# A change to a kernel

A Trainium2 kernel in raw Bass. Each change is traced through the code before it is run; then its result is given, and at the end why.

## The inputs

From the reference program:

~~~python
D_MODEL = 1024
BATCH = 1
SEQ = 512
DEPTH = 2
MLA_HEADS = 4
MLA_Q_RANK = 256
MLA_KV_RANK = 128
MLA_NOPE = 64
MLA_ROPE = 32
MLA_V = 64
MLA_Q_BLOCK = 128
SC_WIDTH = 256
SC_KERNEL = 3
CF_WIDTH = 256
CF_KERNEL = 31
GQ_HEADS = 4
GQ_KV_HEADS = 2
GQ_HEAD_DIM = 64
WINDOW = 128
BLOCK = 128
ROPE_THETA = 10000.0
N_EXPERTS = 16
EXPERT_FF = 1024
EC_CAPACITY_FACTOR = 2
LN_EPS = 1e-5
RMS_EPS = 1e-6
DEEPNORM_ALPHA = (2 * DEPTH) ** 0.25
DEEPNORM_BETA = (8 * DEPTH) ** -0.25
NEG_INF = -1e30
IN_SPLITS = (MLA_Q_RANK, MLA_KV_RANK, MLA_ROPE,
             SC_WIDTH, SC_WIDTH, SC_WIDTH,
             CF_WIDTH, CF_WIDTH,
             GQ_HEADS * GQ_HEAD_DIM, GQ_KV_HEADS * GQ_HEAD_DIM, GQ_KV_HEADS * GQ_HEAD_DIM)
D_IN = sum(IN_SPLITS)
D_MIX = MLA_HEADS * MLA_V + SC_WIDTH + CF_WIDTH + GQ_HEADS * GQ_HEAD_DIM
kernel_name = "hybrid_parallel_mla_conv_swa_ecmoe_encoder"
_drawn_inputs = setup_inputs
def setup_inputs(seed: int = 0) -> dict:
    key = jax.random.key(seed)
    ks = jax.random.split(key, 24)
    L = DEPTH
    x = jax.random.normal(ks[0], (BATCH, SEQ, D_MODEL), jnp.float32)
    offset = jax.random.randint(ks[1], (BATCH, 1), 0, 1024, dtype=jnp.int32)
    positions = (offset + jnp.arange(SEQ, dtype=jnp.int32)[None, :]).astype(jnp.int32)
    return {
        "x": x,
        "positions": positions,
        "w_in": _normal(ks[2], (L, D_MODEL, D_IN), D_MODEL ** -0.5),
        "q_norm_g": 1.0 + _normal(ks[3], (L, MLA_Q_RANK), 0.02),
        "w_uq": _normal(ks[4], (L, MLA_Q_RANK, MLA_HEADS * (MLA_NOPE + MLA_ROPE)), MLA_Q_RANK ** -0.5),
        "kv_norm_g": 1.0 + _normal(ks[5], (L, MLA_KV_RANK), 0.02),
        "w_ukv": _normal(ks[6], (L, MLA_KV_RANK, MLA_HEADS * (MLA_NOPE + MLA_V)), MLA_KV_RANK ** -0.5),
        "sconv_w": _normal(ks[7], (L, SC_KERNEL, SC_WIDTH), SC_KERNEL ** -0.5),
        "cconv_w": _normal(ks[8], (L, CF_KERNEL, CF_WIDTH), CF_KERNEL ** -0.5),
        "cconv_b": _normal(ks[9], (L, CF_WIDTH), 0.02),
        "cnorm_g": 1.0 + _normal(ks[10], (L, CF_WIDTH), 0.02),
        "cnorm_b": _normal(ks[11], (L, CF_WIDTH), 0.02),
        "sink": _normal(ks[12], (L, GQ_HEADS), 0.5),
        "w_out": _normal(ks[13], (L, D_MIX, D_MODEL), DEEPNORM_BETA * D_MIX ** -0.5),
        "ln1_g": 1.0 + _normal(ks[14], (L, D_MODEL), 0.02),
        "ln1_b": _normal(ks[15], (L, D_MODEL), 0.02),
        "w_router": _normal(ks[16], (L, D_MODEL, N_EXPERTS), D_MODEL ** -0.5),
        "b_router": _normal(ks[17], (L, N_EXPERTS), 0.01),
        "w_gate": _normal(ks[18], (L, N_EXPERTS, D_MODEL, EXPERT_FF), D_MODEL ** -0.5),
        "w_up": _normal(ks[19], (L, N_EXPERTS, D_MODEL, EXPERT_FF), D_MODEL ** -0.5),
        "w_down": _normal(ks[20], (L, N_EXPERTS, EXPERT_FF, D_MODEL), DEEPNORM_BETA * EXPERT_FF ** -0.5),
        "ln2_g": 1.0 + _normal(ks[21], (L, D_MODEL), 0.02),
        "ln2_b": _normal(ks[22], (L, D_MODEL), 0.02),
    }
def setup_inputs(seed=0):
    import zlib
    import numpy as np
    out = dict(_drawn_inputs(seed))
    spreads = {}
    factors = {'q_norm_g': 8.0,
     'kv_norm_g': 8.0,
     'cconv_b': 8.0,
     'cnorm_g': 8.0,
     'cnorm_b': 8.0,
     'sink': 29.314,
     'b_router': 8.0}
    for name, (base, spread) in spreads.items():
        noise = np.random.default_rng([zlib.crc32(name.encode()), seed]).standard_normal(out[name].shape)
        drawn = base * np.exp(spread * noise) if base else spread * noise
        out[name] = __import__('jax').numpy.asarray(drawn.astype(out[name].dtype))
    for name, factor in factors.items():
        out[name] = (out[name] * factor).astype(out[name].dtype)
    return out
~~~

## The kernel

This version passes the check below. Parts that the changes do not touch are left out, as marked.

~~~python
from contextlib import ExitStack
import concourse.bass as bass
import numpy as np
from concourse import mybir
F32 = mybir.dt.float32
I32 = mybir.dt.int32
I16 = mybir.dt.int16
U32 = mybir.dt.uint32
ALU = mybir.AluOpType
ACT = mybir.ActivationFunctionType
AX_X = mybir.AxisListType.X
P = 128
DEPTH, D, S = 2, 1024, 512
KD = D // P
NT = S // P
MLA_H, NOPE, ROPE, VD = 4, 64, 32, 64
QK = NOPE + ROPE
Q_RANK, KV_RANK = 256, 128
GQ_H, GQ_D = 4, 64
SC_K, CF_K, CF_W = 3, 31, 256
N_EXP, FF, CAP = 16, 1024, 64
PAIRS = N_EXP // 2
LN_EPS, RMS_EPS = 1e-5, 1e-6
ALPHA = (2 * DEPTH) ** 0.25
MLA_SCALE = float(QK) ** -0.5
GQ_SCALE = float(GQ_D) ** -0.5
CF_G, CF_A, SC_C, SC_H, SC_B, KV, GQK, QLAT, GQQ, GQV, KROPE = 0, 2, 4, 6, 8, 10, 11, 12, 14, 16, 17
N_IN = 18
IN_SLOTS = N_IN // 2
RING = 16
SLOT = 2 * FF
WOUT_AT = IN_SLOTS
LN1_AT = WOUT_AT + D // P // 2
MOE_AT = LN1_AT + 2
PAIR_CHUNKS = 3 * KD
LN2_AT = MOE_AT + PAIRS * PAIR_CHUNKS
CHUNKS = LN2_AT + 1
REVS = CHUNKS // RING
BODY_PAIRS = 2
assert CHUNKS % RING == 0 and BODY_PAIRS * PAIR_CHUNKS % RING == 0
PAR = {}
# ... lines 42 to 46 left out
N_PAR = _at
IDENT, ONES, ROT_A, ROT_D, BAND, FREQ = 0, P, 2 * P, 3 * P, 4 * P, 4 * P + 3 * P
N_CONST = FREQ + 1
# ... lines 50 to 52 left out
ROUND = 1.5 * 2.0**23
PI_BELOW = 3.1415925
def bank_uses():
    order = []
# ... lines 57 to 67 left out
    order.append((("var",), 7))
    order += [(("qup", h), 4 + h) for h in range(MLA_H)]
    order += [(("kup", 0), 4), (("kup", 1), 5), (("vup", 0), 6), (("vup", 1), 7)]
    order += [(("rotQ", h), 4 + h) for h in range(MLA_H)] + [(("rotK",), 2)]
    order += [(("YD", 0), 5), (("YD", 1), 6)]
    for i in range(NT * GQ_H):
        order += [(("SD", i), i % 2), (("TD", i), 2 + i % 2)]
    order += [(("YA", 0), 4), (("YA", 1), 7)]
    for i in range(NT * MLA_H):
        order += [(("SA", i), i % 2), (("TA", i), 2 + i % 2)]
    for t in range(NT):
        order += [(("mix", t, n), (2 * t + n) % 4) for n in range(2)]
        order += [(("x1T", t, half), 4 + half) for half in range(2)]
# ... lines 81 to 97 left out
USES, PER_PAIR, PER_LAYER = bank_uses()
def trunk(nc, x_in, positions, w_in, w_uq, w_ukv, w_router, params, w_out, ln1, ln2, w_gate, w_up, w_down,
          consts, iota, out):
    x1_rows = nc.dram_tensor("x1_rows", (S, D), F32, kind="Internal").ap()
    with ExitStack() as ctx:
        def sb(name, shape, dt=F32):
            return ctx.enter_context(nc.sbuf_tensor(name, shape, dt))
        def sem(name):
            return ctx.enter_context(nc.semaphore(name))
# ... lines 107 to 109 left out
        cos_a, sin_a, cos_d, sin_d = (sb(n, [P, S]) for n in ("cos_a", "sin_a", "cos_d", "sin_d"))
# ... lines 111 to 114 left out
        X = sb("X", [P, NT, D])
        work = sb("work", [P, 11 * 1024])
# ... lines 117 to 119 left out
        ident = cst[:, IDENT:IDENT + P]
# ... lines 121 to 125 left out
        def view(flat, at, *shape):
            n = int(np.prod(shape))
            v = flat[:, at:at + n]
            if len(shape) == 2:
                v = v.rearrange("p (a b) -> p a b", b=shape[1])
            return v
        Xf = X[:].rearrange("p t f -> p (t f)")
# ... lines 133 to 135 left out
        gv = view(Xf, 3584, NT, 2 * GQ_D)
        csq = view(Xf, 0, 2, S)
        crs = view(Xf, 0, S)
        pt_a = view(Xf, 0, NT, S)
        pt_d = view(Xf, 0, GQ_H, 3 * P)
        p_d = view(Xf, 2048, GQ_H, 3 * P)
        p_a = view(Xf, 2048, 3, S)
        tmp_d = view(Xf, 2048, 3, S)
        xT = view(work, 0, KD, S)
        Qh = view(work, 0, MLA_H, S)
        Kh = view(work, 2048, MLA_H, S)
        mix = view(work, 4096, 8, S)
        YA, YB, YC, YD = 0, 2, 4, 6
        qlat = view(work, 8192, 2, S)
        V = view(work, 8192, NT, MLA_H * VD)
        kvlat = view(work, 9216, S)
        gq = view(work, 9728, 2, S)
        gk = view(work, 10752, S)
        pt_b = view(work, 9216, NT, S)
        sq_kv, sq_q, r_kv, r_q = mix[:, YA], (mix[:, YA + 1], mix[:, YD]), mix[:, YD + 1], mix[:, YA]
        x1T = view(work, 0, KD, S)
        xs = view(work, 4096, 2, D)
# ... lines 158 to 161 left out
        G = view(work, 10240, S)
# ... lines 163 to 171 left out
        mx, nmx, rs, rinv = (stat[:, 64 + 16 * i:80 + 16 * i] for i in range(4))
# ... lines 173 to 180 left out
        banks = [ctx.enter_context(nc.psum_tensor(f"bank{i}", [P, 512], F32)) for i in range(8)]
# ... lines 182 to 195 left out
        cos_a_done, rope_a_ready = sem("cos_a_done"), sem("rope_a_ready")
        dmax_ready, dexp_done, dp_ready, pvd_done = (
            sem(n) for n in ("dmax_ready", "dexp_done", "dp_ready", "pvd_done"))
        amax_ready, ap_ready, pva_done = sem("amax_ready"), sem("ap_ready"), sem("pva_done")
# ... lines 200 to 208 left out
        passed = {e: sem(f"passed_{e}") for e in ("dve", "act", "pool", "pe")}
        def at(lay, per_layer, n):
            return lay * per_layer + n
        def bank_count(name, lay, more, pair):
            bank, nth = USES[name]
            if isinstance(pair, int) and pair == 0:
                return bank, lay * PER_LAYER[bank] + (nth + more)
            return bank, lay * PER_LAYER[bank] + pair * PER_PAIR[bank] + (nth + more)
        def full(eng, name, lay, pair=0):
            bank, n = bank_count(name, lay, 1, pair)
            eng.wait_ge(bank_full[bank], n)
        def read_out(eng, name, lay, pair=0):
            bank, n = bank_count(name, lay, 2, pair)
            eng.wait_ge(bank_free[bank], n)
        def before(eng, name, lay, pair=0):
            bank, n = bank_count(name, lay, 1, pair)
            eng.wait_ge(bank_free[bank], n)
        def B(name):
            return banks[USES[name][0]]
        def fullsem(name):
            return bank_full[USES[name][0]]
        def freesem(name):
            return bank_free[USES[name][0]]
        class Steps:
            def __init__(self, eng, s):
                self.eng, self.sem, self.n = eng, s, 0
            def did(self, ins):
                ins.then_inc(self.sem, 1)
                self.n += 1
            def wait(self):
                self.eng.wait_ge(self.sem, self.n)
            def restart(self):
                self.eng.drain()
                self.eng.sem_clear(self.sem)
                self.n = 0
# ... lines 244 to 272 left out
        def slot_in(eng, lay, n, body=0):
            slot = n % RING
            less = 1 if slot == LN1_AT + 1 else 0
            count = lay * (16 * (REVS - less)) + 16 * (n // RING + 1 - less)
            if not isinstance(body, int):
                count = count + body * (16 * BODY_PAIRS * PAIR_CHUNKS // RING)
            eng.wait_ge(slot_full[slot], count)
        @block.tensor
        def _(pe):
            mm = nc.tensor.matmul
            def transposed(name, lay, src, n_blocks, pair=0, retire=0):
                before(pe, name, lay, pair)
                for c in range(n_blocks):
                    ins = nc.tensor.transpose(B(name)[:, c * P:(c + 1) * P], src[:, c * P:(c + 1) * P], ident)
                    if c == 0 and retire:
                        ins.then_inc(chunk_free, retire)
                ins.then_inc(fullsem(name), 1)
# ... lines 290 to 293 left out
            with pe.Fori(0, DEPTH) as lay:
# ... lines 295 to 371 left out
                for j in range(2):
                    name = ("vup", j)
                    before(pe, name, lay)
                    for e in range(2):
                        t = 2 * j + e
                        ins = mm(B(name)[:, e * 256:(e + 1) * 256], kvlat[:, t * P:(t + 1) * P],
                                 wkv[:, MLA_H * NOPE:], start=True, stop=True)
                    ins.then_inc(fullsem(name), 1)
                r = slice(NOPE, QK)
                for h in range(MLA_H):
# ... lines 382 to 384 left out
                    pe.sem_inc(passed["pe"], 1)
                    mm(B(name)[r, :], rot_a[r, r], Qh[r, h, :], start=True, stop=True).then_inc(fullsem(name), 1)
                read_out(pe, ("in", KROPE), lay)
                before(pe, ("rotK",), lay)
                pe.sem_inc(passed["pe"], 1)
                mm(B(("rotK",))[r, :], rot_a[r, r], Kh[r, 0, :], start=True, stop=True).then_inc(fullsem(("rotK",)), 1)
                def window(n):
                    return max(n - 1, 0), min(n + 2, NT)
                def d_scores(i):
                    n, h = divmod(i, GQ_H)
                    lo, hi = window(n)
                    rows = slice(64 * (h // 2), 64 * (h // 2) + 64)
                    before(pe, ("SD", i), lay)
                    mm(B(("SD", i))[:, 0:(hi - lo) * P], gq[rows, h % 2, n * P:(n + 1) * P],
                       gk[rows, lo * P:hi * P], start=True, stop=True).then_inc(fullsem(("SD", i)), 1)
                def d_values(n, j):
                    lo, hi = window(n)
                    if n == 0:
                        before(pe, ("YD", j), lay)
                    for e in range(2):
                        read_out(pe, ("TD", n * GQ_H + 2 * j + e), lay)
                    for kb in range(hi - lo):
                        for e in range(2):
                            h = 2 * j + e
                            ins = mm(B(("YD", j))[64 * e:64 * e + 64, n * P:(n + 1) * P],
                                     gv[:, lo + kb, 64 * j:64 * j + 64], pt_d[:, h, kb * P:(kb + 1) * P],
                                     start=(kb == 0), stop=(kb == hi - lo - 1))
                    ins.then_inc(pvd_done if n < NT - 1 else fullsem(("YD", j)), 1)
                pe.wait_ge(rope_d_ready, at(lay, 3, 3))
                read_out(pe, ("in", GQV), lay)
                d_scores(0)
                d_scores(1)
                for i in range(NT * GQ_H):
                    n, h = divmod(i, GQ_H)
                    lo, hi = window(n)
                    pe.wait_ge(dp_ready, at(lay, NT * GQ_H, i + 1))
                    before(pe, ("TD", i), lay)
                    for kb in range(hi - lo):
                        ins = nc.tensor.transpose(B(("TD", i))[:, kb * P:(kb + 1) * P],
                                                  p_d[:, h, kb * P:(kb + 1) * P], ident)
                    ins.then_inc(fullsem(("TD", i)), 1)
                    if i + 2 < NT * GQ_H:
                        d_scores(i + 2)
                    if h % 2 == 0 and i > 0:
                        d_values((i - 1) // GQ_H, (i - 1) % GQ_H // 2)
                def a_scores(i):
                    h, t = divmod(i, NT)
                    before(pe, ("SA", i), lay)
                    mm(B(("SA", i))[:, :], Qh[0:QK, h, t * P:(t + 1) * P], Kh[0:QK, h, :], start=True, stop=True)\
                        .then_inc(fullsem(("SA", i)), 1)
                def a_values(h):
                    pt = (pt_a, pt_b)[h % 2]
                    j, e = divmod(h, 2)
                    if h == 0:
                        read_out(pe, ("vup", 0), lay)
                        read_out(pe, ("vup", 1), lay)
                    read_out(pe, ("TA", 4 * h + 2), lay)
                    read_out(pe, ("TA", 4 * h + 3), lay)
                    if e == 0:
                        before(pe, ("YA", j), lay)
                    for k in range(NT):
                        ins = mm(B(("YA", j))[64 * e:64 * e + 64, :], V[:, k, h * VD:(h + 1) * VD], pt[:, k],
                                 start=(k == 0), stop=(k == NT - 1))
                    if e == 0:
                        ins.then_inc(pva_done, 1)
                    else:
                        ins.then_inc(fullsem(("YA", j)), 1)
                pe.wait_ge(rope_a_ready, at(lay, 5, 5))
                for h in range(MLA_H // 2):
                    read_out(pe, ("kup", h), lay)
                a_scores(0)
                d_values(NT - 1, 1)
                a_scores(1)
                for i in range(NT * MLA_H):
                    h, t = divmod(i, NT)
                    pe.wait_ge(ap_ready, at(lay, NT * MLA_H, i + 1))
                    before(pe, ("TA", i), lay)
                    for k in range(NT):
                        ins = nc.tensor.transpose(B(("TA", i))[:, k * P:(k + 1) * P],
                                                  p_a[:, i % 3, k * P:(k + 1) * P], ident)
                    ins.then_inc(fullsem(("TA", i)), 1)
                    if i + 2 < NT * MLA_H:
                        a_scores(i + 2)
                    if t == 0 and h > 0:
                        a_values(h - 1)
                a_values(MLA_H - 1)
                def router(t):
                    for half in range(2):
                        read_out(pe, ("x1T", t, half), lay)
                    for k in range(KD):
                        ins = mm(B(("logits",))[:, t * N_EXP:(t + 1) * N_EXP], x1T[:, k, t * P:(t + 1) * P],
                                 wr[:, k, :], start=(k == 0), stop=(k == KD - 1))
                    return ins
                def x1_turned(t, retire=0):
                    pe.wait_ge(x1_ready, at(lay, NT, t + 1))
                    for half in range(2):
                        transposed(("x1T", t, half), lay, X[:, t, half * 512:half * 512 + 512], 4,
                                   retire=retire if half == 0 else 0)
# ... lines 483 to 489 left out
                for t in range(NT):
                    for n in range(2):
                        name = ("mix", t, n)
                        before(pe, name, lay)
                        for k in (4, 5, 2, 3, 6, 7, 0, 1):
# ... lines 495 to 497 left out
                            ins = mm(B(name)[:, :], mix[:, k, t * P:(t + 1) * P], w[:, k % 2, n * 512:(n + 1) * 512],
                                     start=(k == 4), stop=(k == 1))
                        ins.then_inc(fullsem(name), 1)
                    if t >= 2:
                        x1_turned(t - 2, retire=4 if t == NT - 1 else 0)
# ... lines 503 to 505 left out
                x1_turned(3, retire=2)
                router(3).then_inc(fullsem(("logits",)), 1)
                pe.wait_ge(aff_ready, at(lay, 1, 1))
                before(pe, ("affT",), lay)
# ... lines 510 to 583 left out
        def _(v):
            step = Steps(v, dve_step)
            did, wait = step.did, step.wait
            def hold(s, n):
                v.wait_ge(s, n)
                v.sem_inc(passed["dve"], 1)
# ... lines 590 to 624 left out
            def layer_norm(lay, t, gains, second, last):
                k = 4 * second + t
                for c in range(2):
                    did(nc.vector.bn_stats(bn[:, t, 6 * c:6 * c + 6], X[:, t, c * 512:(c + 1) * 512]))
                wait()
                nc.vector.bn_aggr(mv[:, t, :], bn[:, t, :]).then_inc(var_ready, 1)
            def layer_norm_mid(lay, t, second):
                k = 4 * second + t
                v.wait_ge(rstd_ready, at(lay, 2 * NT, k + 1))
                nc.vector.tensor_scalar(nmr[:, t:t + 1], mv[:, t, 0:1], rstd[:, t:t + 1], -1.0,
                                        ALU.mult, ALU.mult).then_inc(nmr_ready, 1)
            def layer_norm_end(lay, t, gains, second, done):
                k = 4 * second + t
                v.wait_ge(gained, at(lay, 2 * NT, k + 1))
                nc.vector.tensor_tensor(X[:, t], X[:, t], gains[:, D:2 * D], ALU.add).then_inc(done, 1)
            with v.Fori(0, DEPTH) as lay:
# ... lines 641 to 718 left out
                for j in range(2):
                    did(nc.vector.tensor_tensor(mix[:, YC + j], mix[:, YC + j], crs, ALU.mult))
                wait()
                for j in range(2):
                    nc.vector.tensor_scalar(mix[:, YC + j], mix[:, YC + j], halfgb[:, j:j + 1], halfgb[:, 2 + j:3 + j],
                                            ALU.mult, ALU.add).then_inc(z_ready, 1)
                v.wait_ge(th_ready, at(lay, 2, 2))
                for j in range(2):
                    nc.vector.scalar_tensor_tensor(out=mix[:, YC + j], in0=csq[:, j], scalar=1.0, in1=mix[:, YC + j],
                                                   op0=ALU.add, op1=ALU.mult).then_inc(yc_ready, 1)
                def d_width(n):
                    return (0 if n > 0 else P), ((min(n + 2, NT) - max(n - 1, 0)) * P)
                def d_max(i):
                    n, h = divmod(i, GQ_H)
                    off, w = d_width(n)
                    if i >= GQ_H:
                        full(v, ("TD", i - GQ_H), lay)
                        v.sem_inc(passed["dve"], 1)
                    full(v, ("SD", i), lay)
                    v.sem_inc(passed["dve"], 1)
                    ins = nc.vector.tensor_tensor_reduce(p_d[:, h, 0:w], B(("SD", i))[:, 0:w], band[:, off:off + w],
                                                         1.0, -3.0e38, ALU.add, ALU.max, mx[:, i:i + 1])
                    ins.then_inc(freesem(("SD", i)), 1)
                    read_out(v, ("SD", i), lay)
                    c = PAR["sink"] + h
                    nc.vector.tensor_scalar(nmx[:, i:i + 1], mx[:, i:i + 1], par[:, c:c + 1], -1.0,
                                            ALU.max, ALU.mult).then_inc(dmax_ready, 1)
                def d_norm(i):
                    n, h = divmod(i, GQ_H)
                    off, w = d_width(n)
                    v.wait_ge(dexp_done, at(lay, NT * GQ_H, i + 1))
                    did(nc.vector.tensor_tensor(rs[:, i:i + 1], rs[:, i:i + 1], snk[:, i:i + 1], ALU.add))
                    wait()
                    did(nc.vector.reciprocal(rinv[:, i:i + 1], rs[:, i:i + 1]))
                    wait()
                    nc.vector.tensor_scalar(p_d[:, h, 0:w], p_d[:, h, 0:w], rinv[:, i:i + 1], None, ALU.mult)\
                        .then_inc(dp_ready, 1)
                hold(rope_d_ready, at(lay, 3, 3))
                d_max(0)
                for i in range(NT * GQ_H):
                    if i + 1 < NT * GQ_H:
                        d_max(i + 1)
                    d_norm(i)
                    if i < MLA_H + 1:
                        r = slice(NOPE, QK)
                        tmp = mix[r, YA + i % 2]
                        if i == 0:
                            hold(cos_a_done, at(lay, 2, 1))
                            full(v, ("rotK",), lay)
                            nc.vector.tensor_tensor(tmp, B(("rotK",))[r, :], sin_a[r, :], ALU.mult)\
                                .then_inc(freesem(("rotK",)), 1)
                            read_out(v, ("rotK",), lay)
                            for h in (1, 2, 3, 0):
                                ins = nc.vector.tensor_tensor(Kh[r, h, :], Kh[r, 0, :], tmp, ALU.add)
                            ins.then_inc(rope_a_ready, 1)
                        else:
                            if i == 1:
                                hold(cos_a_done, at(lay, 2, 2))
                            name = ("rotQ", i - 1)
                            full(v, name, lay)
                            nc.vector.tensor_tensor(tmp, B(name)[r, :], sin_a[r, :], ALU.mult).then_inc(freesem(name), 1)
                            read_out(v, name, lay)
                            nc.vector.tensor_tensor(Qh[r, i - 1, :], Qh[r, i - 1, :], tmp, ALU.add)\
                                .then_inc(rope_a_ready, 1)
                def a_max(i):
                    full(v, ("SA", i), lay)
                    v.sem_inc(passed["dve"], 1)
                    nc.vector.tensor_reduce(nmx[:, i:i + 1], B(("SA", i))[:, :], AX_X, ALU.max, negate=True)\
                        .then_inc(amax_ready, 1)
                def a_norm(i):
                    read_out(v, ("SA", i), lay)
                    did(nc.vector.reciprocal(rinv[:, i:i + 1], rs[:, i:i + 1]))
                    wait()
                    nc.vector.tensor_scalar(p_a[:, i % 3], p_a[:, i % 3], rinv[:, i:i + 1], None, ALU.mult)\
                        .then_inc(ap_ready, 1)
                a_max(0)
                for i in range(NT * MLA_H):
                    if i + 1 < NT * MLA_H:
                        a_max(i + 1)
                    a_norm(i)
                    if i == 1:
                        for j in range(2):
                            full(v, ("YD", j), lay)
                            nc.vector.tensor_copy(mix[:, YD + j], B(("YD", j))[:, :]).then_inc(freesem(("YD", j)), 1)
                for j in range(2):
                    full(v, ("YA", j), lay)
                    nc.vector.tensor_copy(mix[:, YA + j], B(("YA", j))[:, :]).then_inc(freesem(("YA", j)), 1)
                ln1_gb = ring[:, LN1_AT]
                hold(x_back, at(lay, 16, 16))
# ... lines 808 to 829 left out
                br = par[:, PAR["b_router"]:PAR["b_router"] + N_EXP].unsqueeze(1).broadcast_to([P, NT, N_EXP])
                nc.vector.tensor_tensor(lg, lgp, br, ALU.add).then_inc(freesem(("logits",)), 1)
                read_out(v, ("logits",), lay)
                v.sem_inc(passed["dve"], 1)
                did(nc.vector.tensor_reduce(lmax, lg, AX_X, ALU.max))
                wait()
                nc.vector.tensor_tensor(lg, lg, lmax.unsqueeze(2).broadcast_to([P, NT, N_EXP]), ALU.subtract)\
                    .then_inc(lsub_ready, 1)
# ... lines 838 to 912 left out
        def _(ac):
# ... lines 914 to 929 left out
            with ac.Fori(0, DEPTH) as lay:
# ... lines 931 to 943 left out
                def copy_out(name, dst, src=None, scale=1.0, frees=True):
                    full(ac, name, lay)
                    ins = act(dst, B(name)[:, :] if src is None else src, ACT.Copy, scale=scale)
                    if frees:
                        ins.then_inc(freesem(name), 1)
                    return ins
# ... lines 950 to 967 left out
                def inverse_root(name, dst, n, eps):
                    full(ac, name, lay)
                    act(dst, B(name)[:, :], ACT.Ln, scale=1.0 / n, bias=eps).then_inc(freesem(name), 1)
                    read_out(ac, name, lay)
                    act(dst, dst, ACT.Exp, scale=-0.5).then_inc(rnorm_ready, 1)
# ... lines 973 to 975 left out
                for j in range(2):
                    read_out(ac, ("mean",), lay)
                    act(csq[:, j], mix[:, YC + j], ACT.Square).then_inc(csq_ready, 1)
                inverse_root(("ssq", 1), r_q, Q_RANK, c_rms)
                copy_out(("in", GQV), gv[:].rearrange("p t f -> p (t f)"))
# ... lines 981 to 985 left out
                for j in range(2):
                    ac.wait_ge(z_ready, at(lay, 2, 2))
                    act(csq[:, j], mix[:, YC + j], ACT.Tanh).then_inc(th_ready, 1)
                for j in range(2):
                    for e in range(2):
                        copy_out(("kup", j), Kh[0:NOPE, 2 * j + e, :], B(("kup", j))[64 * e:64 * e + 64, :],
                                 frees=(e == 1))
                for j in range(2):
                    copy_out(("vup", j), V[:, 2 * j:2 * j + 2, :].rearrange("p t f -> p (t f)"))
                def d_exp(i):
                    n, h = divmod(i, GQ_H)
                    w = (min(n + 2, NT) - max(n - 1, 0)) * P
                    ac.wait_ge(dmax_ready, at(lay, NT * GQ_H, i + 1))
                    did(act(p_d[:, h, 0:w], p_d[:, h, 0:w], ACT.Exp, bias=nmx[:, i:i + 1], accum_out=rs[:, i:i + 1]))
                    c = PAR["sink"] + h
                    wait()
                    act(snk[:, i:i + 1], par[:, c:c + 1], ACT.Exp, bias=nmx[:, i:i + 1]).then_inc(dexp_done, 1)
                def d_turned(i):
                    n, h = divmod(i, GQ_H)
                    w = (min(n + 2, NT) - max(n - 1, 0)) * P
                    if i == 0:
                        ac.wait_ge(yc_ready, at(lay, 2, 2))
                        ac.wait_ge(yb_ready, at(lay, 2, 2))
                    if n > 0:
                        ac.wait_ge(pvd_done, at(lay, 2 * (NT - 1), 2 * (n - 1) + h // 2 + 1))
                    full(ac, ("TD", i), lay)
                    act(pt_d[:, h, 0:w], B(("TD", i))[:, 0:w], ACT.Copy).then_inc(freesem(("TD", i)), 1)
                d_exp(0)
                for i in range(NT * GQ_H):
                    if i + 1 < NT * GQ_H:
                        d_exp(i + 1)
                    d_turned(i)
                def a_exp(i):
                    if i < 3:
                        full(ac, ("TD", NT * GQ_H - 1), lay)
                    else:
                        full(ac, ("TA", i - 3), lay)
                    ac.wait_ge(amax_ready, at(lay, NT * MLA_H, i + 1))
                    act(p_a[:, i % 3], B(("SA", i))[:, :], ACT.Exp, bias=nmx[:, i:i + 1],
                        accum_out=rs[:, i:i + 1]).then_inc(freesem(("SA", i)), 1)
                def a_turned(i):
                    h, t = divmod(i, NT)
                    pt = (pt_a, pt_b)[h % 2]
                    if i == 0:
                        full(ac, ("YD", 0), lay)
                        full(ac, ("YD", 1), lay)
                    if h == 2:
                        ac.wait_ge(pva_done, at(lay, 2, 1))
                    if h == 3:
                        full(ac, ("YA", 0), lay)
                    full(ac, ("TA", i), lay)
                    act(pt[:, :, t * P:(t + 1) * P], B(("TA", i))[:, :].rearrange("p (c f) -> p c f", c=NT), ACT.Copy)\
                        .then_inc(freesem(("TA", i)), 1)
                a_exp(0)
                for i in range(NT * MLA_H):
                    if i + 1 < NT * MLA_H:
                        a_exp(i + 1)
                    a_turned(i)
                full(ac, ("YA", 1), lay)
                ac.dma_start(X[:], out.rearrange("(t p) f -> p t f", p=P)).then_inc(x_back, 16)
                def normalize(t, second):
                    k = 4 * second + t
                    ac.wait_ge(nmr_ready, at(lay, 2 * NT, k + 1))
                    act(X[:, t], X[:, t], ACT.Identity, scale=rstd[:, t:t + 1], bias=nmr[:, t:t + 1])\
                        .then_inc(normed, 1)
                def x1_turned(t):
                    ac.wait_ge(x1_ready, at(lay, NT, t + 1))
                    ac.dma_start(x1_rows[t * P:(t + 1) * P], X[:, t]).then_inc(x1_stored, 16)
                    for half in range(2):
                        name = ("x1T", t, half)
                        full(ac, name, lay)
                        act(x1T[:, 4 * half:4 * half + 4, t * P:(t + 1) * P],
                            B(name)[:, :].rearrange("p (c f) -> p c f", c=4), ACT.Copy).then_inc(freesem(name), 1)
                normalize(0, 0)
                normalize(1, 0)
# ... lines 1061 to 1065 left out
                ac.wait_ge(lsub_ready, at(lay, 1, 1))
                act(aff, aff, ACT.Exp).then_inc(lexp_done, 1)
                nc.scalar.preload_act_table(ACT.Silu)
                ac.wait_ge(x1_stored, at(lay, 16 * NT, 16 * NT))
                for t in range(NT):
                    act(X[:, t], X[:, t], ACT.Copy, scale=ALPHA).then_inc(y_init, 1)
                with ac.Fori(0, PAIRS // BODY_PAIRS) as body:
                    for b in range(BODY_PAIRS):
                        pair = body * BODY_PAIRS + b
                        def quarter_copies(kind, dst):
                            for half in range(2):
                                full(ac, (kind, half), lay, pair)
                                act(dst[:, 4 * half:4 * half + 4, :].rearrange("p c f -> p (c f)"),
                                    B((kind, half))[:, :], ACT.Copy).then_inc(freesem((kind, half)), 1)
                        quarter_copies("xsT", xsT)
                        for n in range(2):
# ... lines 1082 to 1100 left out
            def hold(s, n):
                g.wait_ge(s, n)
                g.sem_inc(passed["pool"], 1)
            g.wait_ge(small_ready, 1)
            g.wait_ge(trig_ready, 2)
            def inverse_deviation(lay, t, second):
                hold(var_ready, at(lay, 2 * NT, 4 * second + t + 1))
                did(nc.gpsimd.tensor_scalar(rstd[:, t:t + 1], mv[:, t, 1:2], LN_EPS, None, ALU.add))
                wait()
                tt(rstd[:, t:t + 1], rstd[:, t:t + 1], half_neg, ALU.pow).then_inc(rstd_ready, 1)
            def apply_gain(lay, t, gains, second):
                hold(normed, at(lay, 2 * NT, 4 * second + t + 1))
                tt(X[:, t], X[:, t], gains[:, 0:D], ALU.mult).then_inc(gained, 1)
# ... lines 1114 to 1130 left out
                hold(fullsem(("rotK",)), bank_count(("rotK",), lay, 1, 0)[1])
                tt(Kh[r, 0, :], Kh[r, 0, :], cos_a[r, :], ALU.mult).then_inc(cos_a_done, 1)
                for h in range(MLA_H):
                    hold(fullsem(("rotQ", h)), bank_count(("rotQ", h), lay, 1, 0)[1])
# ... lines 1135 to 1146 left out
                def gather(b, pair, count):
                    nc.gpsimd.tensor_copy(cur[:, b:b + 1], slot_i[:, bass.ds(pair, 1)]).then_inc(cur_ready, 1)
                    hold(cur_ready, count)
                    nc.gpsimd.indirect_dma_start(xs[:, b, :], None, x1_rows,
                                                 bass.IndirectOffsetOnAxis(ap=cur[:, b:b + 1], axis=0))\
                        .then_inc(xs_full[b], 16)
# ... lines 1153 to 1171 left out
    for at, block in ((ROT_A, ROPE), (ROT_D, GQ_D)):
# ... lines 1173 to 1185 left out
    q_lat, kv, k_rope, sc_b, sc_c, sc_h, cf_a, cf_g, gq_q, gq_k, gq_v = (
        np.arange(e - n, e) for e, n in zip(ends, sizes))
    gq_q = gq_q.reshape(GQ_H, GQ_D)[[0, 2, 1, 3]].ravel()
    order = np.concatenate([cf_g, cf_a, sc_c, sc_h, sc_b, kv, gq_k, q_lat, gq_q, gq_v, k_rope])
# ... lines 1190 to 1193 left out
    def on_partitions(v):
        n = v.shape[-1] // P
        return v.reshape(DEPTH, -1, n, P).transpose(0, 3, 2, 1).reshape(DEPTH, P, -1)
    def every(v):
        return np.broadcast_to(v[:, None, :], (DEPTH, P, v.shape[-1]))
# ... lines 1199 to 1208 left out
def kernel(**inputs):
    import concourse.bacc as bacc
    from concourse.bass_utils import run_bass_kernel_spmd
    nc = bacc.Bacc("TRN2", target_bir_lowering=False, num_devices=1)
    arrays = {k: np.ascontiguousarray(v) for k, v in lay_out({k: np.asarray(v) for k, v in inputs.items()}).items()}
    aps = {k: nc.dram_tensor(k, v.shape, mybir.dt.from_np(v.dtype), kind="ExternalInput").ap()
           for k, v in arrays.items()}
    out = nc.dram_tensor("out", (S, D), F32, kind="ExternalOutput").ap()
    trunk(nc, **aps, out=out)
    r = run_bass_kernel_spmd(nc, [arrays], core_ids=[0])
    return r.results[0]["out"].reshape(1, S, D)
~~~

## The check

Each version is built for the chip and then run in the instruction-level simulator with its race detector on. The run must end, and the outputs must be finite and agree with the reference within bounds. A version can fail by a data race, a semaphore race, a deadlock, NaN or inf, wrong values, a read of memory that it has not written, or a refusal by the build. The simulator fills memory that was never written with NaN and refuses most reads of bytes that still belong to an earlier tile.

## Change 1, to the kernel above

~~~diff
--- before.py
+++ after.py
@@ -68,13 +68,13 @@
     order.append((("var",), 7))
     order += [(("qup", h), 4 + h) for h in range(MLA_H)]
     order += [(("kup", 0), 4), (("kup", 1), 5), (("vup", 0), 6), (("vup", 1), 7)]
-    order += [(("rotQ", h), 4 + h) for h in range(MLA_H)] + [(("rotK",), 2)]
+    order += [(("rotQ", h), (7, 4, 5, 6)[h]) for h in range(MLA_H)] + [(("rotK",), 2)]
     order += [(("YD", 0), 5), (("YD", 1), 6)]
     for i in range(NT * GQ_H):
-        order += [(("SD", i), i % 2), (("TD", i), 2 + i % 2)]
+        order += [(("SD", i), (0, 1, 4, 7)[i % 4]), (("TD", i), 2 + i % 2)]
     order += [(("YA", 0), 4), (("YA", 1), 7)]
     for i in range(NT * MLA_H):
-        order += [(("SA", i), i % 2), (("TA", i), 2 + i % 2)]
+        order += [(("SA", i), (0, 1, 5, 6)[i % 4]), (("TA", i), 2 + i % 2)]
     for t in range(NT):
         order += [(("mix", t, n), (2 * t + n) % 4) for n in range(2)]
         order += [(("x1T", t, half), 4 + half) for half in range(2)]
@@ -136,10 +136,10 @@
         gv = view(Xf, 3584, NT, 2 * GQ_D)
         csq = view(Xf, 0, 2, S)
         crs = view(Xf, 0, S)
-        pt_a = view(Xf, 0, NT, S)
+        pt_a = view(Xf, 0, 4, S)
         pt_d = view(Xf, 0, GQ_H, 3 * P)
         p_d = view(Xf, 2048, GQ_H, 3 * P)
-        p_a = view(Xf, 2048, 3, S)
+        p_a = view(Xf, 2048, 4, S)
         tmp_d = view(Xf, 2048, 3, S)
         xT = view(work, 0, KD, S)
         Qh = view(work, 0, MLA_H, S)
@@ -151,7 +151,6 @@
         kvlat = view(work, 9216, S)
         gq = view(work, 9728, 2, S)
         gk = view(work, 10752, S)
-        pt_b = view(work, 9216, NT, S)
         sq_kv, sq_q, r_kv, r_q = mix[:, YA], (mix[:, YA + 1], mix[:, YD]), mix[:, YD + 1], mix[:, YA]
         x1T = view(work, 0, KD, S)
         xs = view(work, 4096, 2, D)
@@ -412,8 +411,13 @@
                     ins.then_inc(pvd_done if n < NT - 1 else fullsem(("YD", j)), 1)
                 pe.wait_ge(rope_d_ready, at(lay, 3, 3))
                 read_out(pe, ("in", GQV), lay)
-                d_scores(0)
-                d_scores(1)
+                def a_scores(i):
+                    h, t = 2 * (i // 8) + i % 2, i // 2 % NT
+                    before(pe, ("SA", i), lay)
+                    mm(B(("SA", i))[:, :], Qh[0:QK, h, t * P:(t + 1) * P], Kh[0:QK, h, :], start=True, stop=True)\
+                        .then_inc(fullsem(("SA", i)), 1)
+                for i in range(4):
+                    d_scores(i)
                 for i in range(NT * GQ_H):
                     n, h = divmod(i, GQ_H)
                     lo, hi = window(n)
@@ -423,51 +427,46 @@
                         ins = nc.tensor.transpose(B(("TD", i))[:, kb * P:(kb + 1) * P],
                                                   p_d[:, h, kb * P:(kb + 1) * P], ident)
                     ins.then_inc(fullsem(("TD", i)), 1)
-                    if i + 2 < NT * GQ_H:
-                        d_scores(i + 2)
+                    if i + 4 < NT * GQ_H:
+                        d_scores(i + 4)
+                    elif i + 4 == NT * GQ_H:
+                        pe.wait_ge(rope_a_ready, at(lay, 5, 5))
+                        for j in range(MLA_H // 2):
+                            read_out(pe, ("kup", j), lay)
+                        a_scores(0)
+                    elif i + 4 == NT * GQ_H + 1:
+                        a_scores(1)
                     if h % 2 == 0 and i > 0:
                         d_values((i - 1) // GQ_H, (i - 1) % GQ_H // 2)
-                def a_scores(i):
-                    h, t = divmod(i, NT)
-                    before(pe, ("SA", i), lay)
-                    mm(B(("SA", i))[:, :], Qh[0:QK, h, t * P:(t + 1) * P], Kh[0:QK, h, :], start=True, stop=True)\
-                        .then_inc(fullsem(("SA", i)), 1)
-                def a_values(h):
-                    pt = (pt_a, pt_b)[h % 2]
-                    j, e = divmod(h, 2)
-                    if h == 0:
-                        read_out(pe, ("vup", 0), lay)
-                        read_out(pe, ("vup", 1), lay)
-                    read_out(pe, ("TA", 4 * h + 2), lay)
-                    read_out(pe, ("TA", 4 * h + 3), lay)
-                    if e == 0:
+                def a_values(j, t):
+                    if t == 0:
+                        if j == 0:
+                            read_out(pe, ("vup", 0), lay)
+                            read_out(pe, ("vup", 1), lay)
                         before(pe, ("YA", j), lay)
+                    for e in range(2):
+                        read_out(pe, ("TA", 8 * j + 2 * t + e), lay)
                     for k in range(NT):
-                        ins = mm(B(("YA", j))[64 * e:64 * e + 64, :], V[:, k, h * VD:(h + 1) * VD], pt[:, k],
-                                 start=(k == 0), stop=(k == NT - 1))
-                    if e == 0:
-                        ins.then_inc(pva_done, 1)
-                    else:
-                        ins.then_inc(fullsem(("YA", j)), 1)
-                pe.wait_ge(rope_a_ready, at(lay, 5, 5))
-                for h in range(MLA_H // 2):
-                    read_out(pe, ("kup", h), lay)
-                a_scores(0)
+                        for e in range(2):
+                            h = 2 * j + e
+                            ins = mm(B(("YA", j))[64 * e:64 * e + 64, t * P:(t + 1) * P],
+                                     V[:, k, h * VD:(h + 1) * VD], pt_a[:, (2 * t + e) % 4, k * P:(k + 1) * P],
+                                     start=(k == 0), stop=(k == NT - 1))
+                    ins.then_inc(pva_done if t < NT - 1 else fullsem(("YA", j)), 1)
                 d_values(NT - 1, 1)
-                a_scores(1)
                 for i in range(NT * MLA_H):
-                    h, t = divmod(i, NT)
                     pe.wait_ge(ap_ready, at(lay, NT * MLA_H, i + 1))
                     before(pe, ("TA", i), lay)
                     for k in range(NT):
                         ins = nc.tensor.transpose(B(("TA", i))[:, k * P:(k + 1) * P],
-                                                  p_a[:, i % 3, k * P:(k + 1) * P], ident)
+                                                  p_a[:, i % 4, k * P:(k + 1) * P], ident)
                     ins.then_inc(fullsem(("TA", i)), 1)
-                    if i + 2 < NT * MLA_H:
-                        a_scores(i + 2)
-                    if t == 0 and h > 0:
-                        a_values(h - 1)
-                a_values(MLA_H - 1)
+                    for later in ((2, 3, 4) if i == 0 else (i + 4,)):
+                        if later < NT * MLA_H:
+                            a_scores(later)
+                    if i % 2 == 0 and i > 0:
+                        a_values((i - 2) // 8, (i - 2) // 2 % NT)
+                a_values(1, NT - 1)
                 def router(t):
                     for half in range(2):
                         read_out(pe, ("x1T", t, half), lay)
@@ -754,32 +753,6 @@
                     nc.vector.tensor_scalar(p_d[:, h, 0:w], p_d[:, h, 0:w], rinv[:, i:i + 1], None, ALU.mult)\
                         .then_inc(dp_ready, 1)
                 hold(rope_d_ready, at(lay, 3, 3))
-                d_max(0)
-                for i in range(NT * GQ_H):
-                    if i + 1 < NT * GQ_H:
-                        d_max(i + 1)
-                    d_norm(i)
-                    if i < MLA_H + 1:
-                        r = slice(NOPE, QK)
-                        tmp = mix[r, YA + i % 2]
-                        if i == 0:
-                            hold(cos_a_done, at(lay, 2, 1))
-                            full(v, ("rotK",), lay)
-                            nc.vector.tensor_tensor(tmp, B(("rotK",))[r, :], sin_a[r, :], ALU.mult)\
-                                .then_inc(freesem(("rotK",)), 1)
-                            read_out(v, ("rotK",), lay)
-                            for h in (1, 2, 3, 0):
-                                ins = nc.vector.tensor_tensor(Kh[r, h, :], Kh[r, 0, :], tmp, ALU.add)
-                            ins.then_inc(rope_a_ready, 1)
-                        else:
-                            if i == 1:
-                                hold(cos_a_done, at(lay, 2, 2))
-                            name = ("rotQ", i - 1)
-                            full(v, name, lay)
-                            nc.vector.tensor_tensor(tmp, B(name)[r, :], sin_a[r, :], ALU.mult).then_inc(freesem(name), 1)
-                            read_out(v, name, lay)
-                            nc.vector.tensor_tensor(Qh[r, i - 1, :], Qh[r, i - 1, :], tmp, ALU.add)\
-                                .then_inc(rope_a_ready, 1)
                 def a_max(i):
                     full(v, ("SA", i), lay)
                     v.sem_inc(passed["dve"], 1)
@@ -789,17 +762,50 @@
                     read_out(v, ("SA", i), lay)
                     did(nc.vector.reciprocal(rinv[:, i:i + 1], rs[:, i:i + 1]))
                     wait()
-                    nc.vector.tensor_scalar(p_a[:, i % 3], p_a[:, i % 3], rinv[:, i:i + 1], None, ALU.mult)\
+                    nc.vector.tensor_scalar(p_a[:, i % 4], p_a[:, i % 4], rinv[:, i:i + 1], None, ALU.mult)\
                         .then_inc(ap_ready, 1)
-                a_max(0)
-                for i in range(NT * MLA_H):
-                    if i + 1 < NT * MLA_H:
-                        a_max(i + 1)
+                r = slice(NOPE, QK)
+                def k_rope():
+                    tmp = mix[r, YA]
+                    hold(cos_a_done, at(lay, 2, 1))
+                    full(v, ("rotK",), lay)
+                    nc.vector.tensor_tensor(tmp, B(("rotK",))[r, :], sin_a[r, :], ALU.mult)\
+                        .then_inc(freesem(("rotK",)), 1)
+                    read_out(v, ("rotK",), lay)
+                    for h in (1, 2, 3, 0):
+                        ins = nc.vector.tensor_tensor(Kh[r, h, :], Kh[r, 0, :], tmp, ALU.add)
+                    ins.then_inc(rope_a_ready, 1)
+                def q_rope(h):
+                    tmp = mix[r, YA + (h + 1) % 2]
+                    if h == 0:
+                        hold(cos_a_done, at(lay, 2, 2))
+                    name = ("rotQ", h)
+                    full(v, name, lay)
+                    nc.vector.tensor_tensor(tmp, B(name)[r, :], sin_a[r, :], ALU.mult).then_inc(freesem(name), 1)
+                    read_out(v, name, lay)
+                    nc.vector.tensor_tensor(Qh[r, h, :], Qh[r, h, :], tmp, ALU.add).then_inc(rope_a_ready, 1)
+                d_max(0)
+                d_max(1)
+                k_rope()
+                q_rope(0)
+                q_rope(1)
+                for i in range(NT * GQ_H):
+                    if i + 2 < NT * GQ_H:
+                        d_max(i + 2)
+                    else:
+                        a_max(i + 2 - NT * GQ_H)
+                    d_norm(i)
+                    if i < 2:
+                        q_rope(2 + i)
+                a_norm(0)
+                for j in range(2):
+                    full(v, ("YD", j), lay)
+                    nc.vector.tensor_copy(mix[:, YD + j], B(("YD", j))[:, :]).then_inc(freesem(("YD", j)), 1)
+                a_max(2)
+                for i in range(1, NT * MLA_H):
+                    if i + 2 < NT * MLA_H:
+                        a_max(i + 2)
                     a_norm(i)
-                    if i == 1:
-                        for j in range(2):
-                            full(v, ("YD", j), lay)
-                            nc.vector.tensor_copy(mix[:, YD + j], B(("YD", j))[:, :]).then_inc(freesem(("YD", j)), 1)
                 for j in range(2):
                     full(v, ("YA", j), lay)
                     nc.vector.tensor_copy(mix[:, YA + j], B(("YA", j))[:, :]).then_inc(freesem(("YA", j)), 1)
@@ -1010,36 +1016,39 @@
                         ac.wait_ge(pvd_done, at(lay, 2 * (NT - 1), 2 * (n - 1) + h // 2 + 1))
                     full(ac, ("TD", i), lay)
                     act(pt_d[:, h, 0:w], B(("TD", i))[:, 0:w], ACT.Copy).then_inc(freesem(("TD", i)), 1)
-                d_exp(0)
-                for i in range(NT * GQ_H):
-                    if i + 1 < NT * GQ_H:
-                        d_exp(i + 1)
-                    d_turned(i)
                 def a_exp(i):
                     if i < 3:
-                        full(ac, ("TD", NT * GQ_H - 1), lay)
-                    else:
-                        full(ac, ("TA", i - 3), lay)
+                        full(ac, ("TD", NT * GQ_H - 3 + i), lay)
+                    elif i > 3:
+                        full(ac, ("TA", i - 4), lay)
                     ac.wait_ge(amax_ready, at(lay, NT * MLA_H, i + 1))
-                    act(p_a[:, i % 3], B(("SA", i))[:, :], ACT.Exp, bias=nmx[:, i:i + 1],
+                    act(p_a[:, i % 4], B(("SA", i))[:, :], ACT.Exp, bias=nmx[:, i:i + 1],
                         accum_out=rs[:, i:i + 1]).then_inc(freesem(("SA", i)), 1)
                 def a_turned(i):
-                    h, t = divmod(i, NT)
-                    pt = (pt_a, pt_b)[h % 2]
                     if i == 0:
                         full(ac, ("YD", 0), lay)
                         full(ac, ("YD", 1), lay)
-                    if h == 2:
-                        ac.wait_ge(pva_done, at(lay, 2, 1))
-                    if h == 3:
-                        full(ac, ("YA", 0), lay)
+                    if i >= 4:
+                        j, t = (i - 4) // 8, (i - 4) // 2 % NT
+                        if t < NT - 1:
+                            ac.wait_ge(pva_done, at(lay, 2 * (NT - 1), (NT - 1) * j + t + 1))
+                        else:
+                            full(ac, ("YA", j), lay)
                     full(ac, ("TA", i), lay)
-                    act(pt[:, :, t * P:(t + 1) * P], B(("TA", i))[:, :].rearrange("p (c f) -> p c f", c=NT), ACT.Copy)\
-                        .then_inc(freesem(("TA", i)), 1)
-                a_exp(0)
-                for i in range(NT * MLA_H):
-                    if i + 1 < NT * MLA_H:
-                        a_exp(i + 1)
+                    act(pt_a[:, i % 4], B(("TA", i))[:, :], ACT.Copy).then_inc(freesem(("TA", i)), 1)
+                d_exp(0)
+                d_exp(1)
+                for i in range(NT * GQ_H):
+                    if i + 2 < NT * GQ_H:
+                        d_exp(i + 2)
+                    else:
+                        a_exp(i + 2 - NT * GQ_H)
+                    d_turned(i)
+                a_turned(0)
+                a_exp(2)
+                for i in range(1, NT * MLA_H):
+                    if i + 2 < NT * MLA_H:
+                        a_exp(i + 2)
                     a_turned(i)
                 full(ac, ("YA", 1), lay)
                 ac.dma_start(X[:], out.rearrange("(t p) f -> p t f", p=P)).then_inc(x_back, 16)
~~~

### Trace

1. Hunks in order.
- `bank_uses`: rotQ heads 0..3 go to banks 7, 4, 5, 6; SD cycles over 0, 1, 4, 7; SA cycles over 0, 1, 5, 6. TD and TA stay on 2 and 3, YD on 5 and 6, YA on 4 and 7.
- Views: `p_a` has four slots at Xf 2048..4096; `pt_a` keeps its size; `pt_b` is gone.
- PE: four `d_scores` ahead; `a_scores(0)` and `a_scores(1)` inside the D loop; A index becomes `h, t = 2 * (i // 8) + i % 2, i // 2 % NT`; `a_values(j, t)` works per query block.
- DVE: both maxima run two ahead; `k_rope` and `q_rope` move out; the YD copies sit after `a_norm(0)`.
- ACT: both exps run two ahead; `a_turned` writes `pt_a[:, i % 4]`; `pva_done` counts six per layer.

2. Does `p_a` slot 3 destroy `gv`? Slot 3 is Xf 2048+1536 = 3584..4096, exactly `gv = view(Xf, 3584, NT, 2 * GQ_D)`. Its last reader is `d_values(3, 1)`. `a_exp(3)` has no TD or TA wait, but ACT issues `a_turned(0)`, `a_exp(2)`, `a_exp(3)`, and `a_turned(0)` begins with `full(ac, ("YD", 0), lay)` and `full(ac, ("YD", 1), lay)`. Those counts come from the last matmuls of `d_values(3, 0)` and `d_values(3, 1)`; the Trainium skill's TensorE page states that matmuls complete in program order. The wait precedes the write.

3. Slots 0..2 against `p_d`. Rows h0..h3 start at 2048, 2432, 2816, 3200. Slot 0 covers h0 and most of h1, slot 1 the rest of h1 and most of h2, slot 2 the rest of h2 and h3. `full(ac, ("TD", NT * GQ_H - 3 + i), lay)` gives TD 13, 14, 15, which are h1, h2, h3 of n = 3. Each slot starts after the last transpose that reads its rows. For i = 4 the wait is TA 0, the last transpose read of slot 0. The DVE scaling of these rows precedes via `dp_ready` or `ap_ready`.

4. Are the bank counts in the order of use?
- Bank 4: kup0, rotQ1, SD 2/6/10/14, YA0, x1T.
- Bank 5: kup1, rotQ2, YD0, SA 2/6/10/14, x1T.
- Bank 6: vup0, rotQ3, YD1, SA 3/7/11/15.
- Bank 7: vup1, rotQ0, SD 3/7/11/15, YA1.
PE issues them so, since `a_scores(2)` and `a_scores(3)` come after both YD groups. The first lines of the rotQ loop and the later uses are left out, but printed uses go through names.

5. Start of the D loop: can it stop? PE issues `d_scores(0)` and `(1)` on banks 0 and 1, then `before` for SD 2 wants rotQ1 freed. DVE runs `d_max(0)`, `d_max(1)`, `k_rope`, `q_rope(0)`, `q_rope(1)`, freeing banks 7 and 4 before asking for SD 2. `cos_a_done` comes from Pool after rotK and rotQ are full, which PE issues before any score. rotQ0 wants vup1 copied, which ACT does before `d_exp(0)`. Part of Pool's code is left out; no printed line makes it wait on `d_norm(0)`. YD0 and YD1 want rotQ2 and rotQ3 freed: `q_rope(2)` and `(3)` run in trips 0 and 1, while `d_values(0, 0)` is at PE trip 2, after `dp_ready` 3.

6. Middle trip. DVE at i = 6: `d_max(8)` waits TD 4 and SD 8. PE issues both at trip 4, after `dp_ready` 5, already given by `d_norm(4)`. SD 8 uses bank 0, freed by `d_max(4)`. TD 4 needs bank 2 freed by `d_turned(2)`. ACT's `d_turned(4)` needs `pvd_done` 1, from PE trip 2. No circle.

7. Crossing into A. PE trips 12 and 13 issue SA 0 and SA 1 after SD 12 and SD 13 are freed. DVE takes them at trips 14 and 15, ACT likewise. `nmx`, `rs` and `rinv` columns 0 and 1 are rewritten when DVE has waited `dexp_done` of at least 14, and ACT's write of `rs` follows `amax_ready`. After the loop, `d_values(3, 1)` needs TD 14 and 15 read out, which follows `d_norm(15)`. DVE then does `a_norm(0)`, copies YD and frees banks 5 and 6; PE trip 0 issues TA 0 and SA 2, 3, 4; only then does DVE need SA 2 for `a_max(2)`. This order closes.

8. Could ACT's YD wait become a semaphore race, now that SA 2 raises `bank_full[5]` while ACT may still be waiting? The wait is a lower bound and every increment of that semaphore comes from PE matmuls or transposes that complete in order. Any value at or above the YD count proves YD complete. `bank_free[5]` is raised by DVE for YD0 and by ACT for SA 2, but ACT reaches SA 2 only through `amax_ready`, after PE's `before` saw the YD0 release. Ordered.

9. A steady state. DVE at i = 3 does `a_max(5)`, issued at PE trip 1 after `ap_ready` 2. At PE trip i, SA i+4 reuses the bank freed by `a_exp(i)`, which `ap_ready` i+1 implies. `a_values(0, 0)` at PE trip 2 needs TA 0 and 1 read, and `a_turned(1)` follows `a_exp(3)`, whose maximum needs only SA 3. `a_turned(4)` waits `pva_done` 1 from that group. `a_turned(10)` gives j = 0, t = 3, so `full YA 0`, from PE trip 8. `a_turned(12)` waits 4, from trip 10. `a_turned(14)` waits 5, from trip 12. Last group: `a_values(1, 3)` after TA 14 and 15. Six per layer matches `2 * (NT - 1)`.

10. Values. i = 8j + 2t + e, so `(2 * t + e) % 4` equals `i % 4`, and h = 2j + e. Each TA block k holds keys on partitions and queries on columns; `k * P:(k + 1) * P` against `V[:, k, ...]` yields columns t*P of YA. The two e groups interleave in one bank, but on rows 0..63 and 64..127. The Trainium skill's PSUM page makes `first_mm` clear bits per bank and quadrant, so neither clears the other; earlier t groups are finished and keep their data.

11. Rope temporaries. `k_rope` writes `mix[r, YA]`, waits on its own release through `read_out`, then adds; `q_rope(0)` uses YA+1 and waits likewise, so `q_rope(1)` rewrites YA well behind the four adds on the same engine. `Kh` and `Qh` reach PE through `rope_a_ready` 5.

12. Reads of one bank by two engines: ACT's exp of SA follows `amax_ready`, thus after DVE's reduce. The final DMA into X follows `full YA 1`, after all reads of `pt_a` and `p_a`. The `passed` increments per layer keep their number.

13. No fault was found. The riskiest new access is `a_exp(3)` writing over `gv`, closed by the YD waits at the start of `a_turned(0)`. What remains is unseen Pool and bank lines. The forecast is a pass.

Verdict before the run: it passes the check (chance of passing: 88 in 100).

### Result

The version passed the check.

## Why change 1 passed

A near version deadlocked:

~~~text
DeadlockException: Deadlock detected!
simulate(): machine quiescent with 12 timeline(s) still parked — deadlock:
  Core 0: PE waits for ACT, ACT waits for DVE, DVE waits for PE.
  The program has branches, so an instruction said to be still to come may never run.
  Core 0: PE is stuck at I-912 (Matmult, kernel.py:397): bank_free4 (Sem129) is 7 and must be >= 8. ACT I-3259 (Activation, kernel.py:939) adds 1 on each pass of its loop, and ACT is stuck in that loop at I-3459; 17 more instructions would add to it.
[cut]
~~~

From that version to this one:

~~~diff
--- before.py
+++ after.py
@@ -69,5 +69,5 @@
     order += [(("qup", h), 4 + h) for h in range(MLA_H)]
     order += [(("kup", 0), 4), (("kup", 1), 5), (("vup", 0), 6), (("vup", 1), 7)]
-    order += [(("rotQ", h), 4 + h) for h in range(MLA_H)] + [(("rotK",), 2)]
+    order += [(("rotQ", h), (7, 4, 5, 6)[h]) for h in range(MLA_H)] + [(("rotK",), 2)]
     order += [(("YD", 0), 5), (("YD", 1), 6)]
     for i in range(NT * GQ_H):
@@ -765,6 +765,29 @@
                     nc.vector.tensor_scalar(p_a[:, i % 4], p_a[:, i % 4], rinv[:, i:i + 1], None, ALU.mult)\
                         .then_inc(ap_ready, 1)
+                r = slice(NOPE, QK)
+                def k_rope():
+                    tmp = mix[r, YA]
+                    hold(cos_a_done, at(lay, 2, 1))
+                    full(v, ("rotK",), lay)
+                    nc.vector.tensor_tensor(tmp, B(("rotK",))[r, :], sin_a[r, :], ALU.mult)\
+                        .then_inc(freesem(("rotK",)), 1)
+                    read_out(v, ("rotK",), lay)
+                    for h in (1, 2, 3, 0):
+                        ins = nc.vector.tensor_tensor(Kh[r, h, :], Kh[r, 0, :], tmp, ALU.add)
+                    ins.then_inc(rope_a_ready, 1)
+                def q_rope(h):
+                    tmp = mix[r, YA + (h + 1) % 2]
+                    if h == 0:
+                        hold(cos_a_done, at(lay, 2, 2))
+                    name = ("rotQ", h)
+                    full(v, name, lay)
+                    nc.vector.tensor_tensor(tmp, B(name)[r, :], sin_a[r, :], ALU.mult).then_inc(freesem(name), 1)
+                    read_out(v, name, lay)
+                    nc.vector.tensor_tensor(Qh[r, h, :], Qh[r, h, :], tmp, ALU.add).then_inc(rope_a_ready, 1)
                 d_max(0)
                 d_max(1)
+                k_rope()
+                q_rope(0)
+                q_rope(1)
                 for i in range(NT * GQ_H):
                     if i + 2 < NT * GQ_H:
@@ -773,25 +796,6 @@
                         a_max(i + 2 - NT * GQ_H)
                     d_norm(i)
-                    if i < MLA_H + 1:
-                        r = slice(NOPE, QK)
-                        tmp = mix[r, YA + i % 2]
-                        if i == 0:
-                            hold(cos_a_done, at(lay, 2, 1))
-                            full(v, ("rotK",), lay)
-                            nc.vector.tensor_tensor(tmp, B(("rotK",))[r, :], sin_a[r, :], ALU.mult)\
-                                .then_inc(freesem(("rotK",)), 1)
-                            read_out(v, ("rotK",), lay)
-                            for h in (1, 2, 3, 0):
-                                ins = nc.vector.tensor_tensor(Kh[r, h, :], Kh[r, 0, :], tmp, ALU.add)
-                            ins.then_inc(rope_a_ready, 1)
-                        else:
-                            if i == 1:
-                                hold(cos_a_done, at(lay, 2, 2))
-                            name = ("rotQ", i - 1)
-                            full(v, name, lay)
-                            nc.vector.tensor_tensor(tmp, B(name)[r, :], sin_a[r, :], ALU.mult).then_inc(freesem(name), 1)
-                            read_out(v, name, lay)
-                            nc.vector.tensor_tensor(Qh[r, i - 1, :], Qh[r, i - 1, :], tmp, ALU.add)\
-                                .then_inc(rope_a_ready, 1)
+                    if i < 2:
+                        q_rope(2 + i)
                 a_norm(0)
                 for j in range(2):
~~~

The easiest place to break is the start of the D loop. `(0, 1, 4, 7)[i % 4]` puts SD 2 on bank 4 and SD 3 on bank 7, where rotQ results wait to be read. The rule comes from the code: `before` holds a score until the bank's previous user is released.

In the near version rotQ0 sat on bank 4 and rotQ3 on bank 7, and DVE released them only after `d_norm(i)`, in trips 1 and 4. In trip 0 DVE asks for SD 2 first, inside `d_max(2)`. PE cannot issue SD 2 until rotQ0 is released, and DVE cannot reach that release. The message fits: PE is stuck on `bank_free4`, 7 where 8 is needed. That the stuck matmul is SD 2 is likely. The message names an ACT instruction as an adder, but by the code the missing increment is DVE's rotQ0 release; ACT then waits for `dmax_ready`.

In this version `k_rope()`, `q_rope(0)` and `q_rope(1)` run before the loop, and `(7, 4, 5, 6)[h]` makes those two heads the holders of banks 7 and 4. The move needs the remap: with `4 + h`, rotQ3 on bank 7 would be released by `q_rope(3)` in trip 1, after `d_max(3)` had asked for SD 3 (not run). Banks 5 and 6 are released in trips 0 and 1, before YD needs them.

On a chip. No chip run of this version is shown, and a pass in the simulator leaves that open.

The trace in hindsight. The forecast was right. Step 5 decided it: it shows DVE "freeing banks 7 and 4 before asking for SD 2", the order whose absence stopped the near version.

Step 3 is false in "slot 0 covers h0 and most of h1": slot 0 is 2048..2560 and h1 starts at 2432, so it holds 128 of h1's 384 columns. The closing still holds, because `a_exp(0)` waits for TD 13, which reads h1.

Step 13 ranked the `gv` overwrite as riskiest. The near run points to the bank releases of step 5 instead.

Steps 4 and 5 rested partly on left-out lines of the rotQ loop and of Pool. The pass settles in the simulator that these cause no stop there.

To carry over. When scores are issued further ahead onto banks that still hold another stage's results, check for each bank that the engine releases the old result before its own first wait for the new one. Check the bank map and the release order together.
